# A change to a kernel

A Trainium2 kernel in Tile. Each change is traced through the code before it is run; then its result is given, and at the end why.

## The inputs

From the reference program:

~~~python
D_MODEL = 1024
BATCH = 1
SEQ = 256
DEPTH = 2
HEAD_DIM = 64
MIX_WIDTH = D_MODEL
DIFF_WIDTH = MIX_WIDTH // 2
MOBA_WIDTH = MIX_WIDTH - DIFF_WIDTH
DIFF_HEADS = DIFF_WIDTH // (2 * HEAD_DIM)
DIFF_V_DIM = 2 * HEAD_DIM
MOBA_HEADS = MOBA_WIDTH // HEAD_DIM
PROJ_WIDTH = 3 * DIFF_WIDTH + 3 * MOBA_WIDTH
N_BIAS_HEADS = DIFF_HEADS + MOBA_HEADS
D_FF = ((8 * D_MODEL // 3 + 127) // 128) * 128
CONV_WIDTH = 3
DIFF_Q_BLOCK = 128
MOBA_BLOCK = 256
MOBA_TOPK = 3
MOBA_Q_CHUNK = 64
REL_BUCKETS = 32
REL_MAX_EXACT = REL_BUCKETS // 2
REL_MAX_DISTANCE = 1024
NORM_EPS = 1e-6
kernel_name = "hymba_diffattn_moba_convffn_trunk"
_drawn_inputs = setup_inputs
def setup_inputs(seed: int = 0) -> dict:
    key = jax.random.key(seed)
    ks = jax.random.split(key, 14)
    f32 = jnp.float32
    nrm = lambda k, s: jax.random.normal(k, s, f32)
    resid = (2 * DEPTH) ** -0.5
    return {
        'x': nrm(ks[0], (BATCH, SEQ, D_MODEL)),
        'ln_attn_g': 1.0 + 0.02 * nrm(ks[1], (DEPTH, D_MODEL)),
        'w_in': nrm(ks[2], (DEPTH, D_MODEL, PROJ_WIDTH)) * D_MODEL ** -0.5,
        'qk_norm_g': 1.0 + 0.02 * nrm(ks[3], (DEPTH, 4, HEAD_DIM)),
        'diff_lambda': 0.1 * nrm(ks[4], (DEPTH, 4, HEAD_DIM)),
        'diff_subln_g': 1.0 + 0.02 * nrm(ks[5], (DEPTH, DIFF_V_DIM)),
        'w_out': nrm(ks[6], (DEPTH, MIX_WIDTH, D_MODEL)) * MIX_WIDTH ** -0.5 * resid,
        'ln_ffn_g': 1.0 + 0.02 * nrm(ks[7], (DEPTH, D_MODEL)),
        'w_up': nrm(ks[8], (DEPTH, D_MODEL, 2 * D_FF)) * D_MODEL ** -0.5,
        'conv_w': nrm(ks[9], (DEPTH, CONV_WIDTH, 2 * D_FF)) * CONV_WIDTH ** -0.5,
        'conv_b': 0.02 * nrm(ks[10], (DEPTH, 2 * D_FF)),
        'w_down': nrm(ks[11], (DEPTH, D_FF, D_MODEL)) * D_FF ** -0.5 * resid,
        'rel_bias': 0.5 * nrm(ks[12], (REL_BUCKETS, N_BIAS_HEADS)),
    }
def setup_inputs(seed=0):
    import zlib
    import numpy as np
    out = dict(_drawn_inputs(seed))
    spreads = {}
    factors = {'ln_attn_g': 4.034,
     'qk_norm_g': 5.848,
     'diff_subln_g': 7.175,
     'ln_ffn_g': 4.862,
     'conv_b': 4.899}
    for name, (base, spread) in spreads.items():
        noise = np.random.default_rng([zlib.crc32(name.encode()), seed]).standard_normal(out[name].shape)
        drawn = base * np.exp(spread * noise) if base else spread * noise
        out[name] = __import__('jax').numpy.asarray(drawn.astype(out[name].dtype))
    for name, factor in factors.items():
        out[name] = (out[name] * factor).astype(out[name].dtype)
    return out
~~~

## The kernel

This version passes the check below. Lines that stand in the diff are not repeated here, as marked.

~~~python
import math
from contextlib import ExitStack
import numpy as np
import concourse.bass as bass
import concourse.tile as tile
from concourse import mybir
# ... lines 7 to 12 stand in the diff
AX = mybir.AxisListType
DEPTH = 2
S = 256
D = 1024
KD = D // 128
FF = 2816
# ... lines 19 to 31 stand in the diff
def trunk_kernel(ctx: ExitStack, tc: tile.TileContext, x, wi, wo, wu, wd, ln_g, qk_g, lam_v, sub_g,
                 cw, cb, rel, onehot, maskrow, out):
    nc = tc.nc
    pe, act, dve, pool = nc.tensor, nc.scalar, nc.vector, nc.gpsimd
    consts = ctx.enter_context(tc.tile_pool(name="consts", bufs=1))
    wpool = ctx.enter_context(tc.tile_pool(name="weights", bufs=1))
# ... lines 38 to 54 stand in the diff
    raws = {}
    chains = []
# ... lines 57 to 94 stand in the diff
    def run_due():
        while True:
            due = sorted(c[:2] for c in chains if c[0] <= state["slot"])
            if not due:
                return
            c = next(c for c in chains if c[:2] == due[0])
            chains.remove(c)
            try:
                d = next(c[2])
            except StopIteration:
                continue
            chains.append((state["slot"] + d, c[1], c[2]))
    def tick():
        state["slot"] += 1
        run_due()
        if may_emit(1):
            emit_part()
    def mm3(o, lh, ll, rh, rl, start, stop):
        pe.matmul(o, lh, rh, start=start, stop=False)
        pe.matmul(o, lh, rl, start=False, stop=False)
# ... lines 115 to 147 stand in the diff
        pool.tensor_tensor(o, v[:, :n], mhalf[:, :n], op=OP.pow)
    def layer_norm(t, g, dst, delay, acc=None):
        ss = work.tile([128, 2], F32, name="ln_ss")
        h = work.tile([128, D], F32, name="ln_h")
        for n in range(2):
            o = slice(n * 512, (n + 1) * 512)
            if acc is not None:
                dve.tensor_add(xs[:, t, o], acc[n], xs[:, t, o])
            act.activation(h[:, o], xs[:, t, o], AF.Square, accum_out=ss[:, n:n + 1])
        r = work.tile([128, 1], F32, name="ln_r")
        pool.tensor_add(r, ss[:, 0:1], ss[:, 1:2])
# ... lines 159 to 165 stand in the diff
            tp = psum.tile([128, 4, 128], F32, name="tp", bufs=2)
            for k in range(4):
                c = (n * 4 + k) * 128
                pe.transpose(tp[:, k, :], h[:, c:c + 128], ident)
            hi = dst[0][:, n * 4:n * 4 + 4, t * 128:(t + 1) * 128]
            lo = dst[1][:, n * 4:n * 4 + 4, t * 128:(t + 1) * 128]
            act.copy(hi, tp)
            dve.tensor_sub(lo, tp, hi.bitcast(F32))
    def new_act():
        return (work.tile([128, KD, S], F32R, name="acth"), work.tile([128, KD, S], F32R, name="actl"))
    small = {}
    def late_consts():
        qkg = consts.tile([128, DEPTH, 4], F32, name="qkg")
        nc.scalar.dma_start(qkg, qk_g)
        sg = consts.tile([128, DEPTH], F32, name="sg")
        nc.scalar.dma_start(sg, sub_g)
        cwt = consts.tile([128, DEPTH, 3, 2, NJ], F32, name="cwt")
        nc.scalar.dma_start(cwt, cw)
        cbt = consts.tile([128, DEPTH, 2, NJ], F32, name="cbt")
        nc.scalar.dma_start(cbt, cb)
        lv = work.tile([128, DEPTH, 2, 2, 64], F32, name="qk_sq")
        nc.scalar.dma_start(lv, bass.AP(tensor=lam_v.tensor, offset=lam_v.offset, ap=[[0, 128], [1, DEPTH * 256]]))
        rl = consts.tile([32, 12], F32, name="rl")
        nc.scalar.dma_start(rl, rel)
        oh = work.tile([32, 384], F32, name="qk_sq")
# ... lines 191 to 197 stand in the diff
        lamv = consts.tile([128, DEPTH], F32, name="lamv")
        scr = consts.tile([128, 64], F32, name="lscr")
        for l in range(DEPTH):
            li = 0.8 - 0.6 * math.exp(-0.3 * l)
            dve.tensor_scalar(sg2[:, l:l + 1], sg[:, l:l + 1], 1.0 - li, None, op0=OP.mult)
            for m in range(2):
                dve.scalar_tensor_tensor(scr, lv[:, l, m, 0, :], 1.0, lv[:, l, m, 1, :], op0=OP.mult, op1=OP.mult,
                                         accum_out=lam[:, l, m:m + 1])
            act.activation(lam[:, l, :], lam[:, l, :], AF.Exp)
            dve.tensor_sub(lamv[:, l:l + 1], lam[:, l, 0:1], lam[:, l, 1:2])
            dve.tensor_scalar(lamv[:, l:l + 1], lamv[:, l:l + 1], li, None, op0=OP.add)
        small.update(qkg=qkg, sg=sg2, cw=cwt, cb=cbt, lam=lamv)
        bp = psum.tile([128, 512], F32, name="tp", bufs=2)
        pe.matmul(bp[:12, :384], rl, oh, start=True, stop=True)
        be = work.tile([12, 384], F32, name="qk_n")
# ... lines 213 to 228 stand in the diff
            dve.tensor_add(o, acc[n], o)
    def attention_layer(l, hT, yT):
        qkT = {}
        for c in GAIN_OF:
            qkT[c] = work.tile([128, 4, S], F32, name=f"qkT{c}", bufs=1)
        v = {c: work.tile([128, 2, 512], F32, name=f"v{c}", bufs=1) for c in (2, 5)}
        pt0 = work.tile([128, 12, S], F32, name="pt0", bufs=1)
# ... lines 236 to 253 stand in the diff
            yield 1
            act.activation(qkT[c][:, :, t * 128:(t + 1) * 128], tp, AF.Copy,
                           scale=small["qkg"][:, l, GAIN_OF[c]:GAIN_OF[c] + 1])
            done.add((c, t))
        def softmax_chain(diff, a, t):
# ... lines 259 to 284 stand in the diff
                act.activation(e[:, 1, :n], e[:, 1, :n], AF.Copy, scale=su[:, 1:2])
                dve.scalar_tensor_tensor(e[:, 0, :n], e[:, 0, :n], su[:, 0:1], e[:, 1, :n],
                                         op0=OP.mult, op1=OP.subtract)
# ... lines 288 to 294 stand in the diff
            for b in range(t + 1):
                for s in range(m):
                    pe.transpose(tp[:, b, s, :], e[:, s, b * 128:(b + 1) * 128], ident)
            yield 1
            act.copy(pt0[:, h:h + m, t * 128:(t + 1) * 128], tp[:, 0, :m, :])
            if t:
                act.copy(pt1[:, h:h + m, :], tp[:, 1, :m, :])
            done.add(("p", diff, a, t))
        def diff_chain(t):
# ... lines 304 to 309 stand in the diff
                pe.matmul(ps[:, h, :], pt0[:, h, t * 128:(t + 1) * 128], vh[:, 0, :], start=True, stop=not t)
                if t:
                    pe.matmul(ps[:, h, :], pt1[:, h, :], vh[:, 1, :], start=False, stop=True)
# ... lines 313 to 327 stand in the diff
            yield 1
            hi = yT[0][:, 0:4, t * 128:(t + 1) * 128]
            g = small["sg"][:, l:l + 1]
            act.activation(hi, tp, AF.Copy, scale=g)
            dve.scalar_tensor_tensor(yT[1][:, 0:4, t * 128:(t + 1) * 128], tp, g, hi.bitcast(F32),
                                     op0=OP.mult, op1=OP.subtract)
            done.add(("y", t))
        def moba_chain(a):
            while not all([("p", False, a, u) in done for u in range(2)] + [("v", 5, u) in done for u in range(2)]):
                yield 1
            ps = psum.tile([128, 512], F32, name="lg", bufs=2)
            for s in range(2):
                h = 4 + 2 * a + s
                o = ps[64 * s:64 * s + 64]
                vc = slice((2 * a + s) * 64, (2 * a + s + 1) * 64)
                pe.matmul(o[:, 0:S], v[5][:, 0, vc], pt0[:, h, :], start=True, stop=False)
                pe.matmul(o[:, 128:S], v[5][:, 1, vc], pt1[:, h, :], start=False, stop=True)
            yield 1
            hi = yT[0][:, 4 + a, :]
            act.copy(hi, ps[:, :S])
            dve.tensor_sub(yT[1][:, 4 + a, :], ps[:, :S], hi.bitcast(F32))
            done.add(("y", 4 + a))
        def v_chain(c, t, acc):
            act.copy(v[c][:, t, :], acc)
            done.add(("v", c, t))
            return
            yield
# ... lines 355 to 401 stand in the diff
        for t in range(2):
            for k in range(4, KD):
                part(t, k)
            start(ln_chain(t, acc[t]))
            run_due()
    def ffn_layer(l, hT, last):
        acc = [[psum.tile([128, 512], F32, name="acc", bufs=4) for _ in range(2)] for _ in range(2)]
# ... lines 409 to 427 stand in the diff
                for t in range(2):
                    pe.transpose(ps[z][:, t * 128:(t + 1) * 128], pre[j][:, t, z * 128:(z + 1) * 128], ident)
# ... lines 430 to 480 stand in the diff
                up_rows(j, t)
        for j in range(2):
            up_turn(j)
        for j in range(2, NJ):
            up_cols(j)
            if j - LAG < NJ - HOLD:
                down(j - LAG, 0)
                down(j - LAG, 1)
        for t in range(2):
            for k in range(NJ - HOLD, NJ):
                down(k, t)
            last(t, acc[t])
# ... lines 493 to 503 stand in the diff
    for l in range(DEPTH):
        load_lng(2 * l + 1)
# ... lines 506 to 518 stand in the diff
                for n in range(2):
                    nc.sync.dma_start(out[t, :, n * 512:(n + 1) * 512], xs[:, t, n * 512:(n + 1) * 512])
            ffn_layer(l, h2, finish)
def _layout(inp):
    a = {k: np.asarray(v) for k, v in inp.items()}
# ... lines 524 to 536 stand in the diff
    o["sub_g"] = c(a["diff_subln_g"].T)
    o["cw"] = c(a["conv_w"].reshape(DEPTH, 3, 2, NJ, 128).transpose(4, 0, 1, 2, 3))
    o["cb"] = c(a["conv_b"].reshape(DEPTH, 2, NJ, 128).transpose(3, 0, 1, 2))
    o["rel"] = c(a["rel_bias"])
    dist = np.arange(384) - 127
    n = np.maximum(dist, 1)
    large = np.floor(16 + np.log(np.maximum(n, 16) / 16.0) / math.log(64.0) * 16 + 1e-9).astype(np.int64)
    bucket = np.where(dist < 16, np.maximum(dist, 0), np.minimum(large, 31))
    o["onehot"] = ((bucket[None, :] == np.arange(32)[:, None]) & (dist >= 0)[None, :]).astype(np.float32)
    o["maskrow"] = np.broadcast_to(np.where(dist >= 0, 0.0, NEG).astype(np.float32), (12, 384)).copy()
    return o
def kernel(**inputs):
    import concourse.bacc as bacc
    from concourse.bass_utils import run_bass_kernel_spmd
    nc = bacc.Bacc("TRN2", target_bir_lowering=False, num_devices=1)
    arrays, args = {}, []
    for name, arr in _layout(inputs).items():
        arrays[f"in_{name}_dram"] = arr
        args.append(nc.dram_tensor(f"in_{name}_dram", arr.shape, mybir.dt.from_np(arr.dtype),
                                   kind="ExternalInput").ap())
    args.append(nc.dram_tensor("out_0_dram", (2, 128, D), F32, kind="ExternalOutput").ap())
    with tile.TileContext(nc) as tc:
        trunk_kernel(tc, *args)
    r = run_bass_kernel_spmd(nc, [arrays], core_ids=[0])
    return r.results[0]["out_0_dram"].reshape(1, S, D)
~~~

## The check

Each version is built for the chip and then run in the instruction-level simulator with its race detector on. The run must end, and the outputs must be finite and agree with the reference within bounds. A version can fail by a data race, a semaphore race, a deadlock, NaN or inf, wrong values, a read of memory that it has not written, or a refusal by the build. The simulator fills memory that was never written with NaN and refuses most reads of bytes that still belong to an earlier tile. Tile gives a tile its slot at its first write; tiles of one tag take their slots in the order in which the code first writes them, while other ready work may be reordered; a deadlock over slots is found when the kernel is built.

## Change 1, to the kernel above

~~~diff
--- before.py
+++ after.py
@@ -7,6 +7,7 @@
 from concourse._compat import with_exitstack
 F32 = mybir.dt.float32
 F32R = mybir.dt.float32r
+BF16 = mybir.dt.bfloat16
 I32 = mybir.dt.int32
 AF = mybir.ActivationFunctionType
 OP = mybir.AluOpType
@@ -19,13 +20,15 @@
 NJ = FF // 128
 EPS = 1e-6
 NEG = -1.0e30
-UNIT = 2048
 PART = 1024
 RING = 7
-RAWS = 2
+RAWS = 5
 LAG = 2
 CHUNKS = (1, 0, 4, 3, 2, 5)
 HOLD = 4
+SMB = 5
+UNIT_STARTS = {0: (4, 8, 6, 12, 10, 16, 14, 20), 3: (4, 8, 6, 12, 10, 16, 14, 20)}
+HEAT = (6, 6)
 ENGINES = ("PE", "Activation", "DVE", "Pool", "SP")
 GAIN_OF = {0: 0, 1: 1, 3: 2, 4: 3}
 @with_exitstack
@@ -38,17 +41,16 @@
     work = ctx.enter_context(tc.tile_pool(name="work", bufs=2))
     psum = ctx.enter_context(tc.tile_pool(name="psum", bufs=1, space=bass.MemoryType.PSUM))
     ctx.enter_context(tc.manual_schedule(engines={getattr(mybir.EngineType, e) for e in ENGINES}))
-    order = []
+    parts = []
     for l in range(DEPTH):
-        order += [("in", l, i) for i in range(12)]
-        order += [("out", l, i) for i in range(4)]
+        parts += [("in", l, i) for i in range(24)]
+        parts += [("out", l, i) for i in range(8)]
         for j in range(NJ + LAG):
             if j < NJ:
-                order.append(("up", l, j))
-            if j >= LAG and (j - LAG) % 2 == 0:
-                order.append(("down", l, (j - LAG) // 2))
+                parts += [("up", l, 2 * j), ("up", l, 2 * j + 1)]
+            if j >= LAG:
+                parts.append(("down", l, j - LAG))
     src = {"in": wi, "out": wo, "up": wu, "down": wd}
-    parts = [key + (h,) for key in order for h in range(2)]
     where = {key: n for n, key in enumerate(parts)}
     split = {}
     freed = {}
@@ -57,38 +59,32 @@
     state = {"part": 0, "raw": 0, "slot": 0, "seq": 0}
     def load_raw():
         u = state["raw"]
-        if u == len(order):
+        if u == len(parts):
             return
-        kind, l, i = order[u]
+        kind, l, i = parts[u]
         state["raw"] += 1
-        raws[u] = wpool.tile([128, UNIT], F32, name="raw", bufs=RAWS)
-        if u < 2:
-            for h in range(2):
-                nc.sync.dma_start(raws[u][:, h * PART:(h + 1) * PART], src[kind][l, i, :, h * PART:(h + 1) * PART])
-        else:
-            nc.sync.dma_start(raws[u], src[kind][l, i])
+        raws[u] = wpool.tile([128, PART], F32, name="raw", bufs=RAWS)
+        nc.sync.dma_start(raws[u], src[kind][l, i])
     def emit_part():
         m = state["part"]
         state["part"] += 1
-        raw = raws[m // 2][:, (m % 2) * PART:(m % 2 + 1) * PART]
         hi = wpool.tile([128, PART], F32R, name="whi", bufs=RING)
         lo = wpool.tile([128, PART], F32R, name="wlo", bufs=RING)
-        act.copy(hi, raw)
-        dve.tensor_sub(lo, raw, hi.bitcast(F32))
+        act.copy(hi, raws[m])
+        dve.tensor_sub(lo, raws[m], hi.bitcast(F32))
         split[parts[m]] = (hi, lo)
-        if m % 2:
-            load_raw()
+        load_raw()
     def may_emit(age):
         m = state["part"]
         return m < len(parts) and (m < RING or freed.get(m - RING, 1 << 30) + age <= state["slot"])
-    def weights(kind, l, i, h):
-        key = (kind, l, i, h)
+    def weights(kind, l, i):
+        key = (kind, l, i)
         while key not in split:
             assert may_emit(0), key
             emit_part()
         return split[key]
-    def release(kind, l, i, h):
-        freed[where[kind, l, i, h]] = state["slot"]
+    def release(kind, l, i):
+        freed[where[kind, l, i]] = state["slot"]
     def start(gen, delay=0):
         chains.append((state["slot"] + delay, state["seq"], gen))
         state["seq"] += 1
@@ -115,33 +111,41 @@
         pe.matmul(o, ll, rh, start=False, stop=stop)
     xs = consts.tile([128, 2, D], F32, name="xs")
     nc.sync.dma_start(xs[:, 0, :], x[0])
+    grow = work.tile([1, D], F32, name="lng", bufs=1)
+    nc.scalar.dma_start(grow, ln_g[0:1])
+    load_raw()
     load_raw()
     nc.sync.dma_start(xs[:, 1, :], x[1])
-    load_raw()
-    lng = {}
-    lng[0] = work.tile([128, D], F32, name="lng", bufs=1)
-    grow = work.tile([1, D], F32, name="ln_h")
-    nc.scalar.dma_start(grow, ln_g[0:1])
+    for _ in range(2, RAWS):
+        load_raw()
     io = consts.tile([128, 128], I32, name="io")
     pool.iota(io, pattern=[[1, 128]], base=0, channel_multiplier=-1)
-    ident = consts.tile([128, 128], F32, name="ident")
-    dve.tensor_scalar(ident, io, 0.0, None, op0=OP.is_equal)
+    heat = consts.tile([128, 512], BF16, name="heat")
+    dve.memset(heat, 0.0)
     mhalf = consts.tile([128, 8], F32, name="mhalf")
     dve.memset(mhalf, -0.5)
     ones = consts.tile([1, 128], F32, name="ones")
     dve.memset(ones, 1.0)
     warm = consts.tile([128, 2], F32, name="warm")
     dve.memset(warm, 1.0)
+    ident = consts.tile([128, 128], F32, name="ident")
+    dve.tensor_scalar(ident, io, 0.0, None, op0=OP.is_equal)
     act.activation(warm[:, 0:1], warm[:, 0:1], AF.Exp)
     pool.tensor_tensor(warm[:, 1:2], warm[:, 1:2], mhalf[:, 0:1], op=OP.pow)
+    hp = psum.tile([128, 512], F32, name="tp", bufs=2)
+    for _ in range(HEAT[0]):
+        pe.matmul(hp, heat[:, :128], heat, start=True, stop=True)
+    gp = [psum.tile([128, 512], F32, name="lg", bufs=2) for _ in range(2)]
     for n in range(2):
-        gp = psum.tile([128, 512], F32, name="lg", bufs=2)
-        pe.matmul(gp, ones, grow[:, n * 512:(n + 1) * 512], start=True, stop=True)
-        act.copy(lng[0][:, n * 512:(n + 1) * 512], gp)
+        pe.matmul(gp[n], ones, grow[:, n * 512:(n + 1) * 512], start=True, stop=True)
+    for _ in range(HEAT[1]):
+        pe.matmul(hp, heat[:, :128], heat, start=True, stop=True)
+    lng = {}
     def load_lng(i):
         lng[i] = work.tile([128, D], F32, name="lng", bufs=1)
         a = ln_g[i]
         nc.scalar.dma_start(lng[i], bass.AP(tensor=a.tensor, offset=a.offset, ap=[[0, 128], [1, D]]))
+        lng[i] = [lng[i][:, n * 512:(n + 1) * 512] for n in range(2)]
     def rsqrt(o, ss, n, width):
         v = work.tile([128, 8], F32, name="rs_v", bufs=4)
         pool.tensor_scalar(v[:, :n], ss, 1.0 / width, EPS, op0=OP.mult, op1=OP.add)
@@ -159,7 +163,7 @@
         rsqrt(r, r, 1, D)
         for n in range(2):
             o = slice(n * 512, (n + 1) * 512)
-            dve.scalar_tensor_tensor(h[:, o], xs[:, t, o], r, g[:, o], op0=OP.mult, op1=OP.mult)
+            dve.scalar_tensor_tensor(h[:, o], xs[:, t, o], r, g[n], op0=OP.mult, op1=OP.mult)
         if delay:
             yield delay
         for n in range(2):
@@ -191,7 +195,7 @@
         nc.scalar.dma_start(oh, onehot)
         mr = work.tile([12, 384], F32, name="qk_n")
         nc.scalar.dma_start(mr, maskrow)
-        yield 3
+        yield 8
         dve.tensor_scalar(qkg[:, :, 0:3:2], qkg[:, :, 0:3:2], 0.125, None, op0=OP.mult)
         sg2 = consts.tile([128, DEPTH], F32, name="sg2")
         lam = consts.tile([128, DEPTH, 2], F32, name="lam")
@@ -213,16 +217,16 @@
         dve.tensor_add(be, bp[:12, :384], mr)
         bias = consts.tile([128, 12, S], F32, name="bias")
         small.update(bias=bias)
-        yield 2
+        yield 4
         scratch = nc.dram_tensor("bias_rows", (12, 384), F32, kind="Internal").ap()
         nc.scalar.dma_start(scratch, be)
         rev = work.tile([128, 12, S], F32, name="pt0", bufs=1)
         nc.scalar.dma_start(rev, bass.AP(tensor=scratch.tensor, offset=scratch.offset,
                                          ap=[[1, 128], [384, 12], [1, S]]))
-        yield 5
+        yield 12
         for h in range(12):
             act.copy(bias[:, h, :], rev[:, h, ::-1])
-            yield 1
+            yield 2
     def add_back(t, acc):
         for n in range(2):
             o = xs[:, t, n * 512:(n + 1) * 512]
@@ -236,18 +240,19 @@
         pt1 = work.tile([128, 12, 128], F32, name="pt1", bufs=1)
         done = set()
         def qk_chain(c, t, acc):
+            yield 1
             sq = work.tile([128, 512], F32, name="qk_sq")
             act.activation(sq, acc, AF.Square)
-            yield 1
+            yield 2
             ss = work.tile([128, 8], F32, name="qk_ss")
             dve.tensor_reduce(ss, sq.rearrange("p (a b) -> p a b", b=64), axis=AX.X, op=OP.add)
             r = work.tile([128, 8], F32, name="qk_r")
             rsqrt(r, ss, 8, 64)
-            yield 1
+            yield 5
             qn = work.tile([128, 512], F32, name="qk_n")
             dve.tensor_mul(qn.rearrange("p (a b) -> p a b", b=64), acc.rearrange("p (a b) -> p a b", b=64),
                            r[:, :, None].to_broadcast([128, 8, 64]))
-            yield 1
+            yield 2
             tp = psum.tile([128, 4, 128], F32, name="tp", bufs=2)
             for a in range(4):
                 pe.transpose(tp[:, a, :], qn[:, a * 128:(a + 1) * 128], ident)
@@ -259,26 +264,27 @@
             cq, ck = (0, 1) if diff else (3, 4)
             while not all((c, u) in done for c in (cq, ck) for u in range(t + 1)):
                 yield 1
+            yield 1
             qT, kT = qkT[cq], qkT[ck]
             n = 128 * (t + 1)
             lg = [psum.tile([128, 512], F32, name="lg", bufs=2) for _ in range(2)]
-            e = work.tile([128, 2, S], F32, name="sm_e", bufs=4)
+            e = work.tile([128, 2, S], F32, name="sm_e", bufs=SMB)
             mx = work.tile([128, 2], F32, name="sm_mx", bufs=4)
             su = work.tile([128, 2], F32, name="sm_su", bufs=4)
             for s in range(2):
                 p = slice(64 * s, 64 * s + 64)
                 pe.matmul(lg[s][:, :n], qT[p, a, t * 128:(t + 1) * 128], kT[p, a, :n], start=True, stop=True)
-            yield 1
+            yield 1 + t
             for s in range(2):
                 h = a if diff else 4 + 2 * a + s
                 dve.tensor_tensor_reduce(e[:, s, :n], lg[s][:, :n], small["bias"][:, h, S - n:], 1.0, -3.0e38,
                                          OP.add, OP.max, mx[:, s:s + 1])
             dve.tensor_scalar(mx, mx, -1.0, None, op0=OP.mult)
-            yield 1
+            yield 2
             for s in range(2):
                 act.activation(e[:, s, :n], e[:, s, :n], AF.Exp, bias=mx[:, s:s + 1], scale=1.0,
                                accum_out=su[:, s:s + 1])
-            yield 1
+            yield 2
             dve.reciprocal(su, su)
             if diff:
                 dve.tensor_scalar(su[:, 1:2], su[:, 1:2], small["lam"][:, l:l + 1], None, op0=OP.mult)
@@ -288,7 +294,7 @@
             else:
                 for s in range(2):
                     dve.tensor_scalar(e[:, s, :n], e[:, s, :n], su[:, s:s + 1], None, op0=OP.mult)
-            yield 1
+            yield 2
             m = 1 if diff else 2
             h = a if diff else 4 + 2 * a
             tp = psum.tile([128, 2, 2, 128], F32, name="tp", bufs=2)
@@ -304,6 +310,7 @@
             while not all([("p", True, a, u) in done for a in range(4) for u in range(t + 1)]
                           + [("v", 2, u) in done for u in range(t + 1)]):
                 yield 1
+            yield 1
             ps = psum.tile([128, 4, 128], F32, name="lg", bufs=2)
             for h in range(4):
                 vh = v[2][:, :, h * 128:(h + 1) * 128]
@@ -313,15 +320,15 @@
             sq = work.tile([128, 512], F32, name="qk_sq")
             yield 1
             act.activation(sq, ps.rearrange("p a b -> p (a b)"), AF.Square)
-            yield 1
+            yield 2
             ss = work.tile([128, 8], F32, name="qk_ss")
             dve.tensor_reduce(ss[:, :4], sq.rearrange("p (a b) -> p a b", b=128), axis=AX.X, op=OP.add)
             r = work.tile([128, 8], F32, name="qk_r")
             rsqrt(r[:, :4], ss[:, :4], 4, 128)
-            yield 1
+            yield 5
             yn = work.tile([128, 512], F32, name="qk_n")
             dve.tensor_mul(yn.rearrange("p (a b) -> p a b", b=128), ps, r[:, :4, None].to_broadcast([128, 4, 128]))
-            yield 1
+            yield 2
             tp = psum.tile([128, 4, 128], F32, name="tp", bufs=2)
             for h in range(4):
                 pe.transpose(tp[:, h, :], yn[:, h * 128:(h + 1) * 128], ident)
@@ -355,47 +362,52 @@
         base = state["slot"]
         def at(slot, gen):
             start(gen, base + slot - state["slot"])
+        def product(acc, c, i, k, t):
+            wh, wl = weights("in", l, 4 * i + k // 2)
+            a = (k % 2) * 512
+            mm3(acc[t], hT[0][:, k, t * 128:(t + 1) * 128], hT[1][:, k, t * 128:(t + 1) * 128],
+                wh[:, a:a + 512], wl[:, a:a + 512], k == 0, k == KD - 1)
+            if k % 2 and t:
+                release("in", l, 4 * i + k // 2)
+            if k == KD - 1:
+                start(qk_chain(c, t, acc[t]) if c in GAIN_OF else v_chain(c, t, acc[t]))
+            tick()
         for i, c in enumerate(CHUNKS):
             if c in (0, 3):
-                s0 = 8 * i + 8
-                n = 0
-                for t in range(2):
-                    for a in range(4):
-                        at(s0 + 2 * n, softmax_chain(c == 0, a, t))
-                        n += 1
+                n = 16 * i + 16
+                for a in range(4):
+                    at(n + UNIT_STARTS[c][2 * a], softmax_chain(c == 0, a, 0))
+                    at(n + UNIT_STARTS[c][2 * a + 1], softmax_chain(c == 0, a, 1))
             if c == 2:
                 for t in range(2):
-                    at(8 * i + 8 + 2 * t, diff_chain(t))
+                    at(16 * i + 17 + 2 * t, diff_chain(t))
             if c == 5:
                 for a in range(4):
-                    at(8 * i + 8 + a, moba_chain(a))
-            for t in range(2):
-                acc = psum.tile([128, 512], F32, name="acc", bufs=4)
-                for k in range(KD):
-                    wh, wl = weights("in", l, 2 * i + k // 4, (k % 4) // 2)
-                    a = (k % 2) * 512
-                    mm3(acc, hT[0][:, k, t * 128:(t + 1) * 128], hT[1][:, k, t * 128:(t + 1) * 128],
-                        wh[:, a:a + 512], wl[:, a:a + 512], k == 0, k == KD - 1)
-                    if k % 2 and t:
-                        release("in", l, 2 * i + k // 4, (k % 4) // 2)
-                    if k % 2 == 1 and k < KD - 1:
-                        tick()
-                start(qk_chain(c, t, acc) if c in GAIN_OF else v_chain(c, t, acc))
-                tick()
+                    at(16 * i + 17 + a, moba_chain(a))
+            acc = [psum.tile([128, 512], F32, name="acc", bufs=4) for _ in range(2)]
+            if i == 0:
+                for t in range(2):
+                    for k in range(KD):
+                        product(acc, c, i, k, t)
+            else:
+                for k in range(0, KD, 2):
+                    for t in range(2):
+                        product(acc, c, i, k, t)
+                        product(acc, c, i, k + 1, t)
         return done
     def out_layer(l, yT, done, ln_chain):
         acc = [[psum.tile([128, 512], F32, name="acc", bufs=4) for _ in range(2)] for _ in range(2)]
         def part(t, k):
             while (("y", t) if k < 4 else ("y", k)) not in done:
                 tick()
-            wh, wl = weights("out", l, k // 2, k % 2)
+            wh, wl = weights("out", l, k)
             for n in range(2):
                 a = n * 512
                 mm3(acc[t][n], yT[0][:, k, t * 128:(t + 1) * 128], yT[1][:, k, t * 128:(t + 1) * 128],
                     wh[:, a:a + 512], wl[:, a:a + 512], k == 0, k == KD - 1)
-            if t:
-                release("out", l, k // 2, k % 2)
-            tick()
+                if t and n:
+                    release("out", l, k)
+                tick()
         for k in range(4):
             for t in range(2):
                 part(t, k)
@@ -409,19 +421,19 @@
         hid = {}
         pre = {}
         def up_rows(j, t):
-            ps = psum.tile([128, S], F32, name="lg", bufs=2)
+            ps = psum.tile([128, 512], F32, name="lg", bufs=2)
             for k in range(KD):
-                wh, wl = weights("up", l, j, k // 4)
+                wh, wl = weights("up", l, 2 * j + k // 4)
                 a = (k % 4) * 256
-                mm3(ps, hT[0][:, k, t * 128:(t + 1) * 128], hT[1][:, k, t * 128:(t + 1) * 128],
+                mm3(ps[:, :S], hT[0][:, k, t * 128:(t + 1) * 128], hT[1][:, k, t * 128:(t + 1) * 128],
                     wh[:, a:a + 256], wl[:, a:a + 256], k == 0, k == KD - 1)
-                if k % 4 == 3:
-                    if t:
-                        release("up", l, j, k // 4)
+                if k % 2:
+                    if t and k % 4 == 3:
+                        release("up", l, 2 * j + k // 4)
                     tick()
             if t == 0:
                 pre[j] = work.tile([128, 2, S], F32, name="qk_n")
-            act.copy(pre[j][:, t, :], ps)
+            act.copy(pre[j][:, t, :], ps[:, :S])
         def up_turn(j):
             ps = [psum.tile([128, 512], F32, name=n, bufs=2) for n in ("lg", "tp")]
             for z in range(2):
@@ -430,51 +442,62 @@
             start(conv_chain(j, ps))
         def up_cols(j):
             ps = [psum.tile([128, 512], F32, name=n, bufs=2) for n in ("lg", "tp")]
-            for z in range(2):
-                for k in range(KD):
-                    wh, wl = weights("up", l, j, k // 4)
+            def cols(z, ks):
+                for k in ks:
+                    wh, wl = weights("up", l, 2 * j + k // 4)
                     a = (k % 4) * 256 + z * 128
                     mm3(ps[z][:, :S], wh[:, a:a + 128], wl[:, a:a + 128], hT[0][:, k, :], hT[1][:, k, :],
                         k == 0, k == KD - 1)
-                    if k % 4 == 3:
-                        if z:
-                            release("up", l, j, k // 4)
-                        elif k == KD - 1:
-                            start(conv_chain(j, ps), 1)
+                    if k % 2:
+                        if k % 4 == 3 and z:
+                            release("up", l, 2 * j + k // 4)
+                        if k == KD - 1 and z == 0:
+                            start(conv_chain(j, ps), 2)
                         tick()
+            if j < NJ - 1:
+                for k in (0, 4):
+                    for z in range(2):
+                        cols(z, range(k, k + 4))
+            else:
+                for z in range(2):
+                    cols(z, range(KD))
         def conv_chain(j, ps):
             lazy = 2 <= j < NJ - 1
-            cv = work.tile([128, 2, S], F32, name="sm_e", bufs=4)
+            cv = work.tile([128, 2, S], F32, name="sm_e", bufs=SMB)
             w = small["cw"]
             for z in range(2):
                 act.activation(cv[:, z, :], ps[z][:, :S], AF.Identity, scale=w[:, l, 2, z, j:j + 1],
                                bias=small["cb"][:, l, z, j:j + 1])
+                if lazy:
+                    yield 1
                 for d in (1, 2):
                     dve.scalar_tensor_tensor(cv[:, z, d:], ps[z][:, :S - d], w[:, l, 2 - d, z, j:j + 1],
                                              cv[:, z, d:], op0=OP.mult, op1=OP.add)
                 if z == 0:
-                    yield 2 if j >= 2 else 1
-                    act.activation(cv[:, 0, :], cv[:, 0, :], AF.Silu)
+                    yield 2 if lazy else 3 if j == NJ - 1 else 1
+            act.activation(cv[:, 0, :], cv[:, 0, :], AF.Silu)
             if lazy:
-                yield 1
+                yield 2
             hd = work.tile([128, S], F32, name="hd", bufs=2)
             dve.tensor_mul(hd, cv[:, 0, :], cv[:, 1, :])
             if lazy:
-                yield 1
+                yield 2
             hi = hids[:, j % (HOLD + 1), 0, :]
             lo = hids[:, j % (HOLD + 1), 1, :]
             act.copy(hi, hd)
+            if lazy:
+                yield 1
             dve.tensor_sub(lo, hd, hi.bitcast(F32))
             hid[j] = (hi, lo)
         def down(k, t):
-            wh, wl = weights("down", l, k // 2, k % 2)
+            wh, wl = weights("down", l, k)
             for n in range(2):
                 a = n * 512
                 mm3(acc[t][n], hid[k][0][:, t * 128:(t + 1) * 128], hid[k][1][:, t * 128:(t + 1) * 128],
                     wh[:, a:a + 512], wl[:, a:a + 512], k == 0, k == NJ - 1)
-            if t:
-                release("down", l, k // 2, k % 2)
-            tick()
+                if t and n:
+                    release("down", l, k)
+                tick()
         hids = work.tile([128, HOLD + 1, 2, S], F32R, name="hids", tag="pt0", bufs=1)
         for t in range(2):
             for j in range(2):
@@ -493,11 +516,11 @@
             run_due()
     h1 = new_act()
     start(late_consts(), 1)
-    start(layer_norm(0, lng[0], h1, 0))
+    start(layer_norm(0, gp, h1, 0))
     run_due()
     for _ in range(2):
         emit_part()
-    start(layer_norm(1, lng[0], h1, 3))
+    start(layer_norm(1, gp, h1, 7))
     run_due()
     for _ in range(2, 4):
         emit_part()
@@ -506,13 +529,11 @@
         yT = new_act()
         done = attention_layer(l, h1, yT)
         h2 = new_act()
-        out_layer(l, yT, done, lambda t, acc: layer_norm(t, lng[2 * l + 1], h2, 3, acc))
+        out_layer(l, yT, done, lambda t, acc: layer_norm(t, lng[2 * l + 1], h2, 7, acc))
         if l + 1 < DEPTH:
             load_lng(2 * l + 2)
             h1 = new_act()
-            ffn_layer(l, h2, lambda t, acc: start(layer_norm(t, lng[2 * l + 2], h1, 3, acc)))
-            for _ in range(3):
-                tick()
+            ffn_layer(l, h2, lambda t, acc: start(layer_norm(t, lng[2 * l + 2], h1, 7, acc)))
         else:
             def finish(t, acc):
                 add_back(t, acc)
@@ -524,13 +545,12 @@
     c = np.ascontiguousarray
     o = {}
     o["x"] = c(a["x"].reshape(2, 128, D))
-    w = a["w_in"].reshape(DEPTH, 2, 4, 128, 6, 512).transpose(0, 4, 1, 3, 2, 5)
-    o["wi"] = c(w[:, list(CHUNKS)].reshape(DEPTH, 12, 128, UNIT))
-    o["wo"] = c(a["w_out"].reshape(DEPTH, 4, 2, 128, D).transpose(0, 1, 3, 2, 4).reshape(DEPTH, 4, 128, UNIT))
-    o["wu"] = c(a["w_up"].reshape(DEPTH, KD, 128, 2, NJ, 128).transpose(0, 4, 2, 1, 3, 5)
-                .reshape(DEPTH, NJ, 128, UNIT))
-    o["wd"] = c(a["w_down"].reshape(DEPTH, NJ // 2, 2, 128, D).transpose(0, 1, 3, 2, 4)
-                .reshape(DEPTH, NJ // 2, 128, UNIT))
+    w = a["w_in"].reshape(DEPTH, 4, 2, 128, 6, 512).transpose(0, 4, 1, 3, 2, 5)
+    o["wi"] = c(w[:, list(CHUNKS)].reshape(DEPTH, 24, 128, PART))
+    o["wo"] = c(a["w_out"].reshape(DEPTH, 8, 128, PART))
+    o["wu"] = c(a["w_up"].reshape(DEPTH, 2, 4, 128, 2, NJ, 128).transpose(0, 5, 1, 3, 2, 4, 6)
+                .reshape(DEPTH, 2 * NJ, 128, PART))
+    o["wd"] = c(a["w_down"].reshape(DEPTH, NJ, 128, PART))
     o["ln_g"] = c(np.stack([a["ln_attn_g"], a["ln_ffn_g"]], axis=1).reshape(2 * DEPTH, D))
     o["qk_g"] = c(np.tile(a["qk_norm_g"].transpose(2, 0, 1), (2, 1, 1)))
     o["lam_v"] = c(a["diff_lambda"].reshape(DEPTH * 256))
~~~

### Trace

1. Hunks in order.
- Constants: `RAWS = 5`, `SMB = 5`, `UNIT_STARTS`, `HEAT`, `BF16`; `UNIT` is gone.
- Weight stream: one raw load per 1024-column part; keys lose `h`.
- Prologue: `grow` moves to tag `lng`, `heat` and `hp` are new, and both `gp` tiles (tag `lg`) now serve as the norm gain.
- `late_consts`: longer yields.
- `qk_chain`, `softmax_chain`, `diff_chain`: longer yields; tag `sm_e` goes from 4 to 5 buffers.
- Attention, out and FFN loops: one tick per product, interleaved over t.
- `conv_chain`: more yields. Norm delays go from 3 to 7, and three ticks are dropped.
- `_layout`: new packing.

2. Layout. `w_in` becomes (DEPTH, chunk, 4, 128, 2, 512), so part `4 * i + k // 2` holds k = 2·(k//2) + (k%2) at column `(k % 2) * 512`, which `product` reads. `w_up` gives part `2 * j + k // 4`, column `(k % 4) * 256 + z * 128`, which `cols` reads. `wo` and `wd` are plain rows of 128. All match.

3. Raw ring. Do five loads fit five buffers? The prologue loads u = 0..4; `emit_part` for m reads `raws[m]` in both copies and only then calls `load_raw()` for m+5. The slot's readers come first, so this is sound.

4. Split ring of 7. The FFN tail orders up40, up41, down18, up42, up43, down19, down20, down21, then in0. down21 needs up40 freed, and in1 needs down18, released at t = 1 of the last loop. Releases follow part order, so no assert is reached here.

5. Prologue operands. `heat` is memset before its matmuls and both operands are bf16 into fp32 PSUM. `g[n]` is the only PSUM tensor input of its `scalar_tensor_tensor`; the Trainium skill's PSUM page allows VectorE one. `grow`'s readers on PE precede `load_lng(1)`. These are legal.

6. Norm delay 7 without the three ticks. In layer 1, chunk 0 runs t = 0 for eight ticks before t = 1. `layer_norm(1)` resumes on the seventh, so `h1` for t = 1 is written before its first read. In `ffn_layer`, two `up_rows` at t = 0 give 4 + 4 ticks, again one more than 7.

7. `late_consts`. It starts at slot 1, then resumes at 9, 13 and 25, with `bias` copies at 25 + 2h, the last at 47. At slot 9 its seq 0 sorts before the first `qk_chain`'s `sq`, so `lv` and `oh` are read before `qk_sq` is reused. `rev` occupies tag `pt0` until slot 47; whether a softmax writes `pt0` earlier depends on the slots below.

8. When do the units of chunk i = 1 (c = 0) become ready, with layer 0 base 0? Product p runs at slot 16 + p. t = 0, k = 7 is p = 13: the chain starts at 29 and first runs at tick 30. Its yields are 1, 2, 5, 2, 1: `sq` 31, `ss` 33, `qn` 38, transposes 40, `qkT` copy and `done` at 41. For t = 1 (p = 15) the first run is 32, and `done` is at 43.

9. The softmax units start at n = 32 plus `UNIT_STARTS`: a0t0 36, a0t1 40, a1t0 38, a1t1 44, a2t0 42, a2t1 48, a3t0 46, a3t1 52. They were queued before the products, so their seq is lower than the `qk_chain`s' and a poll in the same slot sees `done` unset.
- a0t0 and a1t0 pass at 42, as does a2t0; after the added `yield 1`, all three issue their `lg` matmuls at 43.
- a0t1 and a1t1 pass at 44 and issue at 45.
- a3t0 passes at 46, matmuls at 47.
- a2t1 passes at 48, matmuls at 49.

10. Later stages: reduce at +1+t, exp at +2, scale at +2, transposes at +2. For the t = 0 trio: reduce 44, exp 46, scale 48, transposes 50, `pt0` copy 51. That copy is after 47, so the `rev` question of step 7 closes. For a0t1 and a1t1: reduce 47. For a3t0: reduce 48.

11. Do three units in slot 43 already jam tag `lg` (2 buffers, 2 per unit)? a1t0's matmul waits for a0t0's DVE reduce, emitted at 44. At tick 44, `run_due()` emits the reduces before `emit_part()` adds a DVE subtract that depends on the slot-43 product. Nothing on DVE before those reduces needs a later PE instruction, so that wait resolves. The same holds for a1t1 at 45 against a0t1's reduce at 47: releases in chunk 2 fall at slots 35, 39, 43 and 47, so no weight split comes between.

12. Now tag `sm_e`, `bufs=SMB` = 5. `e` is first written by the reduce. The order is a0t0, a1t0, a2t0 (44), a0t1, a1t1 (47): five tiles. The sixth is a3t0 at 48. Which has been released? The last reader of a0t0's `e` is `pe.transpose(tp[:, b, s, :], e[:, s, ...], ident)`, emitted at 50; the other four are no earlier. So a3t0's `dve.tensor_tensor_reduce(e[:, s, :n], lg[s]...` must wait for PE work of slot 50.

13. What stands on PE before that work? At slot 49, a2t1 emits `pe.matmul(lg[s][:, :n], ...)`. Both `lg` buffers are held by a3t0, whose matmuls ran at 47 and whose reader is the reduce of step 12; no other `lg` tile comes between. Hence:
- PE matmul of a2t1 (49) waits for DVE reduce of a3t0 (48);
- DVE reduce of a3t0 waits for PE transposes of a0t0 (50);
- those transposes stand behind the matmul of 49 on PE.
`manual_schedule(engines=...)` names PE and DVE, and the slot machinery is written to fix their order. Under that order this is a cycle.

14. Could another slot break it? a0t0's scale at 48 sorts before a3t0's reduce by seq, so a0t0 is ready to transpose, but PE does not reach it. The old code had one-slot stages and units two slots apart, so about two `e` tiles were live and four sufficed. The stretched stages, together with readiness at 42 rather than 36, bunch the units.

15. Remaining places. FFN `cv` shares `sm_e` but comes later. In `up_cols`, `ps` on `lg`/`tp` is read within a few slots, and interleaved groups z = 0 and z = 1 lie in different banks. `moba_chain` is delayed only. No earlier fault appears in these.

16. Weighing: the packing, rings and norm delays hold. The slot cycle among `lg`, `sm_e` and PE order occurs in layer 0 at slot 49 and does not depend on timing, only on emission order. The build would be expected to find it. The remaining doubt is whether `manual_schedule` keeps strict order on PE; if ready transposes could overtake, the version would likely pass. The forecast is a deadlock over slots.

Verdict before the run: it deadlocks (chance of passing: 17 in 100).

### Result

The version deadlocked.

~~~text
DeadlockException: Deadlock detected!
Tile raw_638 (needed by I-639, InstDMACopy from kernel.py::67) is waiting for a slot of tag 'raw' (without tag= or offset=, a tile's tag is its name) of pool 'weights' (bufs=5); all of that tag's slots are held by raw_424, raw_446, raw_482, raw_511, raw_568.
Tile lg_649 (needed by I-654, InstMatmult from kernel.py::276) is waiting for a slot of tag 'lg' (without tag= or offset=, a tile's tag is its name) of pool 'psum' (bufs=2); all of that tag's slots are held by lg_607, lg_608.
Tile sm_e_609 (needed by I-631, InstCustomDveAnt from kernel.py::280) is waiting for a slot of tag 'sm_e' (without tag= or offset=, a tile's tag is its name) of pool 'work' (bufs=5); all of that tag's slots are held by sm_e_532, sm_e_539, sm_e_546, sm_e_576, sm_e_583.
If the tiles on a line above must be live at the same time, raise bufs= for their tag or give some of them another tag.
  line 578, in kernel: with tile.TileContext(nc) as tc:
~~~

## Trying a fix

Steps 12 and 13 found it: `sm_e_609` with `lg_607`/`lg_608` is a3t0, `lg_649` a2t1; `raw_638` merely follows. Starts must trail readiness, for both chunks, since the bunching is the fault. Likewise `diff_chain` holds `lg` eight slots amid softmax units; `acc` has two idle buffers then.

~~~diff
--- before.py
+++ after.py
@@ -28,5 +28,5 @@
 HOLD = 4
 SMB = 5
-UNIT_STARTS = {0: (4, 8, 6, 12, 10, 16, 14, 20), 3: (4, 8, 6, 12, 10, 16, 14, 20)}
+UNIT_STARTS = {0: (10, 14, 12, 18, 16, 22, 20, 26), 3: (10, 14, 12, 18, 16, 22, 20, 26)}
 HEAT = (6, 6)
 ENGINES = ("PE", "Activation", "DVE", "Pool", "SP")
@@ -312,5 +312,5 @@
                 yield 1
             yield 1
-            ps = psum.tile([128, 4, 128], F32, name="lg", bufs=2)
+            ps = psum.tile([128, 4, 128], F32, name="acc", bufs=4)
             for h in range(4):
                 vh = v[2][:, :, h * 128:(h + 1) * 128]
~~~

Chunk 1 units now issue matmuls at 43, 45, 47, 49, 51, 53, 55 and 59; a3t0's reduce at 54 follows a0t0's transposes at 50. Every `lg` pair is read before the next needs it. New risk: `acc` fills all four buffers from slot 84, yet chunk 4's pair is read by 80, and the output layer starts at 96 after `diff_chain` reads at 90 and 92. No space grows. A pass is likely, barring left-out lines. Chance of passing: 83 in 100.

The patched version passed the check.

The run confirms that the two hunks together end the deadlock at build and that the outputs stay right; the patched version was not run on a chip. Both hunks passed together, so neither is proven alone. The starts cure the cycle that the build reported. Moving `diff_chain` to `acc` mends a further place that no run had shown. The patch gives up the change's own start offsets and with them some overlap of units. The longer stages and `SMB = 5` stay.

## Why change 1 failed

An instruction that waits for a slot may not stand on its engine ahead of the reader that frees that slot, directly or through another engine's wait. The rule follows from the fixed order that `manual_schedule` gives and from the refusal by the build. Before the change no counter guarded these lines: for the softmax units, the spacing of the starts and the one-slot stages kept each reader ahead of the next unit's writer of that slot.

On a chip. The build stops while the instructions are being ordered, so no program exists and nothing reaches a chip.

The trace in hindsight. In step 4 the remark that releases follow part order is false at the FFN tail: down18 is released only in the last loop, after up42 and up43. Its conclusion stands, because a part needs only the part seven places before it to be freed. Step 1 is loose: the `up` loops tick once per two products, and only the attention loop, after its first chunk, is newly interleaved over t. Steps 9, 10, 12 and 13 decide the case, and their counts hold.

The result settles the doubt of step 16: ready transposes did not overtake the blocked matmul on PE. Steps 13 and 14 rested on a reading of `manual_schedule`, whose printed lines say nothing of strictness. The `raw` line of the message was not foreseen, but it looks like a consequence. The wait of step 11 does resolve, since the build got past it.

Step 15 passes over `diff_chain`. Its `lg` tiles are written at 82 and 84 and read last at 90 and 92, while a3t1 of the second softmax group would need a buffer at 85 under the original starts. No run tested that place alone, so it remains a finding from the code. Step 16 leaves it out when it says that the version would likely pass if ready transposes could overtake: a3t1's own reduce, at 87, stands on DVE ahead of the read at 90, and no transpose is part of that cycle.

To carry over. When a change lengthens the stages of hand-scheduled chains under a fixed engine order, count by slot how many tiles of each tag are live when units become ready together. Check that the reader freeing a slot is emitted before any instruction on its engine that waits for that slot, directly or through another engine, and repeat the count for every other chain that holds the same tag.
